# A change to a kernel

A Trainium2 kernel in raw Bass. Each change is traced through the code before it is run; then its result is given, and at the end why.

## The inputs

From the reference program:

~~~python
D_MODEL = 1024
BATCH = 1
SEQ = 256
DEPTH = 2
N_MEM = 256
D_MIX = D_MODEL
HGRN_DK = 128
HGRN_DV = 128
HGRN_WIDTH = D_MIX // 2
HGRN_HEADS = HGRN_WIDTH // HGRN_DV
HGRN_KW = HGRN_HEADS * HGRN_DK
FOX_DH = 64
FOX_WIDTH = D_MIX - HGRN_WIDTH
FOX_HEADS = FOX_WIDTH // FOX_DH
CHUNK = 64
Q_BLOCK = 128
D_FF = 2816
CROSS_HEADS = 4
CROSS_DH = D_MODEL // CROSS_HEADS
EPS = 1e-6
N_IN = 2 * HGRN_KW + 2 * HGRN_WIDTH + 3 * FOX_WIDTH + FOX_HEADS
HEAD_DIM = 64
ROPE_THETA = 500000.0
ROT_DIMS = HEAD_DIM // 4
NORM_EPS = 1e-6
MASK_BIG = 1e30
NSA_HEADS = 8
NSA_KV_GROUPS = 2
NSA_HPG = NSA_HEADS // NSA_KV_GROUPS
CMP_LEN = 32
CMP_STRIDE = 16
CMP_HIDDEN = 2 * HEAD_DIM
SEL_LEN = 64
SEL_TOPN = 16
SEL_LOCAL = 2
WIN_LEN = 512
DIL_HEADS = 8
DIL_PAIRS = ((128, 1), (512, 4), (2048, 16))
MLA_HEADS = 16
MLA_Q_RANK = 256
MLA_KV_RANK = 128
MLA_NOPE = 64
MLA_ROPE = 32
MLA_V = 64
NSA_Q_W = NSA_HEADS * HEAD_DIM
NSA_KV_W = NSA_KV_GROUPS * HEAD_DIM
NSA_GATE_W = 3 * NSA_HEADS
def setup_inputs(seed=0):
    out = dict(first_inputs(seed))
    for name, value in second_inputs(seed + 1).items():
        if name != "x":
            out[name + "_2"] = value
    return out
def setup_inputs(seed=0):
    import zlib
    import numpy as np
    out = dict(_drawn_inputs(seed))
    spreads = {}
    factors = {'cross_norm': 7.37,
     'mem_norm': 4.362,
     'ffn1_norm_2': 4.638,
     'ffn2_norm_2': 5.34,
     'mix_norm_2': 5.552,
     'nsa_cmp_pos_k_2': 8.0,
     'mla_q_norm_2': 8.0,
     'mla_kv_norm_2': 8.0,
     'final_norm_2': 8.08,
     'nsa_cmp_pos_v_2': 2.952}
    for name, (base, spread) in spreads.items():
        noise = np.random.default_rng([zlib.crc32(name.encode()), seed]).standard_normal(out[name].shape)
        drawn = base * np.exp(spread * noise) if base else spread * noise
        out[name] = jnp.asarray(drawn.astype(out[name].dtype))
    for name, factor in factors.items():
        out[name] = (out[name] * factor).astype(out[name].dtype)
    return out
~~~

## The kernel

This version passes the check below. Parts that the changes do not touch are left out, as marked.

~~~python
import numpy as np
import concourse.bass as bass
from concourse import mybir
F32 = mybir.dt.float32
F32R = mybir.dt.float32r
ALU = mybir.AluOpType
ACTF = mybir.ActivationFunctionType
AX = mybir.AxisListType
P = 128
D = 1024
S = 256
NT = S // P
KT = D // P
# ... lines 14 to 19 left out
HEADS_F, DH_F = 8, 64
CH = 16
BL = 64
# ... lines 23 to 34 left out
SLOT = KT * 512
ACC, GU = (0, 1, 2, 3), ((4, 5), (6, 7))
def shape_constants():
# ... lines 38 to 41 left out
    count = np.zeros((S, S), int)
# ... lines 43 to 77 left out
class Signal:
    counting = True
    def __init__(self, nc, name, by=1):
        self.sem, self.by = nc.alloc_semaphore(name), by
        self.value, self.raised = {}, 0
    def __getitem__(self, key):
        return self.sem, self.value.get(key, 0) if Signal.counting else self.value[key]
    def tick(self, key):
        self.raised += self.by
        if Signal.counting:
            assert key not in self.value, key
            self.value[key] = self.raised
        assert self.value[key] == self.raised, key
        return self.sem, self.by
# ... lines 92 to 105 left out
def carve(arena, limit):
    at = [0]
# ... lines 108 to 116 left out
    take.at = at
    return take
def program(nc, a, c, out):
    def sb(name, shape):
        return nc.alloc_sbuf_tensor(name, shape, F32)
    psum = nc.alloc_psum_tensor("psum", [P, 8, 512], F32)
# ... lines 123 to 126 left out
    ident = sb("ident", [P, P])
# ... lines 128 to 134 left out
    ARENA = 26 * 1024 + 256
# ... lines 136 to 142 left out
    arena, arena_r = place("arena", [P, ARENA])
    hT, heads_hi = place("heads_hi", [P, KT, S])
    final_gain, heads_lo = place("heads_lo", [P, KT, S])
    hat, hat_r = place("hat", [P, NT, D])
    gate, _ = place("gate", [P, 2, S])
    hidden, _ = place("hidden", [P, 2, S])
    _, piece_room = place("piece_room", [P, 3, KT * P], back=NT * D + 4 * S)
    ring, ring_r = place("ring", [P, 2, SLOT])
# ... lines 151 to 158 left out
    def signal(name, by=1):
        signals.append(Signal(nc, name, by))
        return signals[-1]
    x_in, mem_in, setup_in = signal("x_in", 16), signal("mem_in", 16), signal("setup_in", 16)
    mix_in, wide_in, stored = signal("mix_in", 16), signal("wide_in", 16), signal("stored", 16)
    ring_in = [signal(f"ring_in{s}", 16) for s in range(2)]
    gu_in = [signal(f"gu_in{s}", 16) for s in range(2)]
    dn_in = [signal(f"dn_in{s}", 16) for s in range(2)]
    x_new, squared, mean_square, rms, hat_done = (signal(n) for n in ("x_new", "squared", "mean_square", "rms", "hat_done"))
    turned, h_hi, h_lo, h_act, h_dve = (signal(n) for n in ("turned", "h_hi", "h_lo", "h_act", "h_dve"))
    gu_hi, gu_lo, dn_hi, dn_lo = (signal(n) for n in ("gu_hi", "gu_lo", "dn_hi", "dn_lo"))
    gu_done, gu_cross, gu_sum, dn_done = signal("gu_done"), signal("gu_cross"), signal("gu_sum"), signal("dn_done")
    gated, combined, hid_hi_done, hid_lo_done = (signal(n) for n in ("gated", "combined", "hid_hi", "hid_lo"))
    product, product_out = signal("product"), signal("product_out")
    mem_ready, mem_turned, mem_T = signal("mem_ready"), signal("mem_turned"), signal("mem_T")
    setup_pe, setup_act, setup_dve, setup_pool = (signal(f"setup_{n}") for n in ("pe", "act", "dve", "pool"))
    gates_act, gates_dve, keys_done, zeroed, head_rms = (signal(n) for n in ("gates_act", "gates_dve", "keys_done", "zeroed", "head_rms"))
    spread, spread_relu, spread_exp, spread_q, spread_sum = (signal(n) for n in ("spread", "spread_relu", "spread_exp", "spread_q", "spread_sum"))
    picked, diag_sum, diag_done = (signal(n) for n in ("picked", "diag_sum", "diag_done"))
    lin_scored, lin_added, lin_summed, lin_out = (signal(n) for n in ("lin_scored", "lin_added", "lin_summed", "lin_out"))
    oh_act, oh_done, fox_z, fox_u, fox_c = (signal(n) for n in ("oh_act", "oh_done", "fox_z", "fox_u", "fox_c"))
    scored, masked, biased, exped, summed, gate_in, scaled = (signal(n) for n in ("scored", "masked", "biased", "exped", "summed", "gate_in", "scaled"))
    prob_turned, prob_T, weighed = signal("prob_turned"), signal("prob_T"), signal("weighed")
# ... lines 182 to 187 stand in the diff
    even_pe, even_pos, even_gate, even_sig, even_hid = (signal(f"even_{n}") for n in ("pe", "pos", "gate", "sig", "hid"))
    even_kv, even_pc, even_exp = (signal(f"even_{n}") for n in ("kv", "pc", "exp"))
    mla_pe, kr_in = signal("mla_pe"), signal("kr_in")
    latent_sq, latent_mean, latent_rms, latent_hat, latent_act, latent_dve = (signal(f"latent_{n}") for n in ("sq", "mean", "rms", "hat", "act", "dve"))
    turn, cycle, emptied_by = [0], [8], [None] * 8
    def bank(PE, emptied, b=None):
        if b is None:
            b = turn[0] % cycle[0]
            turn[0] += 1
        if emptied_by[b]:
            PE.wait_ge(*emptied_by[b])
        emptied_by[b] = emptied
        return b
    FFN_NORM = (0, 3, 4, 7, 9, 11, 12, 14)
    MIX_NORM = lambda l: 4 * l + 1
    CROSS_NORM = lambda l: 4 * l + 2
    END1, EVEN_NORM, MLA_NORM, END2 = 8, 10, 13, 15
    gain_of = {}
    for l in range(DEPTH):
        for n, g in ((4 * l, 0), (4 * l + 1, 1), (4 * l + 2, 2), (4 * l + 3, 4)):
            gain_of[n] = lambda k, g=g, l=l: gains[:, g, l, k:k + 1]
        for n, g in ((FFN_NORM[4 + 2 * l], 5), ((EVEN_NORM, MLA_NORM)[l], 6), (FFN_NORM[5 + 2 * l], 7)):
            gain_of[n] = lambda k, g=g, l=l: gains[:, g, l, k:k + 1]
    ffn_w = [tuple(a[f"ffn{n}_w_{part}"][l] for part in ("gate", "up", "down")) for l in range(DEPTH) for n in (1, 2)]
    ffn_w += [tuple(a[f"ffn{n}_w_{part}_2"][l] for part in ("gate", "up", "down")) for l in range(DEPTH) for n in (1, 2)]
    def act_square(ACT, n, i, half):
        ACT.wait_ge(*(x_in["x"] if n == 0 else x_new[n, i, half]))
        if i > 0:
            ACT.wait_ge(*squared[n, i - 1, half])
        ACT.activation(squares_junk[half], x[:, i, half * 512:(half + 1) * 512], ACTF.Square, scale=float(D) ** -0.5,
                       accum_out=stat[:, 2 * i + half:2 * i + half + 1]).then_inc(*squared.tick((n, i, half)))
# ... lines 219 to 221 left out
    def dve_norm(DVE, n, i):
        r = stat[:, 4 + i:5 + i]
        DVE.wait_ge(*squared[n, i, 1])
# ... lines 225 to 227 left out
        DVE.tensor_scalar(hat[:, i, :], x[:, i, :], r, None, ALU.mult).then_inc(*hat_done.tick((n, i)))
    def pool_norm(POOL, n):
        for i in range(NT):
            r = stat[:, 4 + i:5 + i]
            POOL.wait_ge(*mean_square[n, i])
            POOL.tensor_tensor(r, r, power[:, 0:1], ALU.pow).then_inc(*rms.tick((n, i)))
    def pe_turn(PE, n, emptied):
        for k0 in range(0, KT, 4):
            PE.wait_ge(*hat_done[n, 0])
            banks = [bank(PE, emptied(k)) for k in range(k0, k0 + 4)]
            for k, b in zip(range(k0, k0 + 4), banks):
                PE.transpose(psum[:, b, 0:P], hat[:, 0, k * P:(k + 1) * P], ident[:, :])
            PE.wait_ge(*hat_done[n, 1])
            for k, b in zip(range(k0, k0 + 4), banks):
                PE.transpose(psum[:, b, P:S], hat[:, 1, k * P:(k + 1) * P], ident[:, :]).then_inc(*turned.tick((n, k)))
            turned_at.update({(n, k): b for k, b in zip(range(k0, k0 + 4), banks)})
    turned_at, product_at, misc_at, out_at, heads_at, score_at = {}, {}, {}, {}, {}, {}
    prob_at, mem_at, rot_at, diag_at, lin_at = {}, {}, {}, {}, {}
    def act_parts(ACT, n, hi):
        for k in range(KT):
            ACT.wait_ge(*turned[n, k])
            ACT.activation(hi[:, k, :], psum[:, turned_at[n, k], 0:S], ACTF.Copy,
                           scale=gain_of[n](k)).then_inc(*h_hi.tick((n, k)))
    def dve_parts(DVE, n, hi, lo):
        for k in range(KT):
            DVE.wait_ge(*h_hi[n, k])
            DVE.scalar_tensor_tensor(lo[:, k, :], psum[:, turned_at[n, k], 0:S], gain_of[n](k), hi[:, k, :].bitcast(F32),
                                     ALU.mult, ALU.subtract).then_inc(*h_lo.tick((n, k)))
    def act_plain(ACT, n):
        for k in range(0, KT, 2):
            ACT.wait_ge(*turned[n, k])
            ACT.activation(hT[:, k, :], psum[:, turned_at[n, k], 0:S], ACTF.Copy,
                           scale=gain_of[n](k)).then_inc(*h_act.tick((n, k)))
    def dve_plain(DVE, n):
        for k in range(1, KT, 2):
            DVE.wait_ge(*turned[n, k])
            DVE.tensor_scalar(hT[:, k, :], psum[:, turned_at[n, k], 0:S], gain_of[n](k), None,
                              ALU.mult).then_inc(*h_dve.tick((n, k)))
    def plain_done(n, k):
        return (h_act if k % 2 == 0 else h_dve)[n, k]
# ... lines 268 to 272 left out
    def weights(name, k, n, of=None):
        return (of or ring)[:, slot_of[name], 0:k * n].rearrange("p (k n) -> p k n", k=k)
    def sp_load(SP, name, src, emptied=None):
        if emptied:
            SP.wait_ge(*emptied)
        SP.dma_start(weights(name, src.shape[1], src.shape[2]), src).then_inc(*ring_in[slot_of[name]].tick(name))
    def loaded(name):
        return ring_in[slot_of[name]][name]
    take = carve(arena_r, ARENA)
# ... lines 282 to 286 left out
    take = carve(arena, ARENA)
# ... lines 288 to 311 left out
    def sp_ffn(SP, f, before_end=None):
# ... lines 313 to 321 left out
    def act_gu_hi(ACT, f, b, j):
        s = b % 2
        ACT.wait_ge(*gu_in[s][f, b, 1])
        ACT.activation(gu_hi_t[:, s, j, :], flat(gu_w[:, s, j, :, :]), ACTF.Copy).then_inc(*gu_hi.tick((f, b, j)))
    def dve_gu_lo(DVE, f, b, j):
        s = b % 2
        DVE.wait_ge(*gu_hi[f, b, j])
        DVE.tensor_tensor(gu_lo_t[:, s, j, :], flat(gu_w[:, s, j, :, :]), gu_hi_t[:, s, j, :].bitcast(F32),
                          ALU.subtract).then_inc(*gu_lo.tick((f, b, j)))
    def act_dn_hi(ACT, f, b):
        s = b % 2
        ACT.wait_ge(*dn_in[s][f, b])
        ACT.activation(dn_hi_t[:, s, :], dn_w[:, s, :], ACTF.Copy).then_inc(*dn_hi.tick((f, b)))
    def dve_dn_lo(DVE, f, b):
        s = b % 2
        DVE.wait_ge(*dn_hi[f, b])
        DVE.tensor_tensor(dn_lo_t[:, s, :], dn_w[:, s, :], dn_hi_t[:, s, :].bitcast(F32),
                          ALU.subtract).then_inc(*dn_lo.tick((f, b)))
# ... lines 340 to 349 left out
    def pe_ffn(PE, f):
# ... lines 351 to 353 left out
        for b in range(FB):
            s = b % 2
            for j in range(2):
                g = bank(PE, gu_sum[f, b], GU[s][j])
                PE.wait_ge(*(gu_hi if b == 0 else gu_lo)[f, b, j])
                for k in range(KT):
                    if b == 0 and j == 0:
                        PE.wait_ge(*h_lo[n, k])
# ... lines 362 to 390 left out
    def act_ffn(ACT, f):
# ... lines 392 to 396 left out
        for b in range(FB):
            s = b % 2
            ACT.wait_ge(*gu_done[f, b])
            ACT.activation(cross_t[:, s, :, :], psum[:, GU[s][0]:GU[s][1] + 1, S:2 * S], ACTF.Copy).then_inc(*gu_cross.tick((f, b)))
# ... lines 401 to 405 left out
            ACT.activation(hid_hi_t[:, s, :], hidden[:, s, :], ACTF.Copy).then_inc(*hid_hi_done.tick((f, b)))
# ... lines 407 to 414 left out
    def dve_ffn(DVE, f):
# ... lines 416 to 420 left out
        for b in range(FB):
# ... lines 422 to 430 left out
            DVE.tensor_tensor(hid_lo_t[:, s, :], hidden[:, s, :], hid_hi_t[:, s, :].bitcast(F32),
                              ALU.subtract).then_inc(*hid_lo_done.tick((f, b)))
# ... lines 433 to 454 left out
    def out_chunk(st, ch, of=None):
        return weights(out_load(st, ch // 2), KT, 512, of)[:, (ch % 2) * kc:(ch % 2 + 1) * kc, :]
    def act_out_hi(ACT, st, at, ch):
        ACT.wait_ge(*loaded(out_load(st, ch // 2)))
        ACT.activation(out_hi_part(at, ch), out_chunk(st, ch), ACTF.Copy).then_inc(*out_hi.tick((st, ch)))
    def dve_out_lo(DVE, st, at, ch):
        DVE.wait_ge(*out_hi[st, ch])
        DVE.tensor_tensor(out_chunk(st, ch, ring_r), out_chunk(st, ch), out_hi_part(at, ch).bitcast(F32),
                          ALU.subtract).then_inc(*out_lo.tick((st, ch)))
# ... lines 464 to 485 left out
    def dve_out(DVE, st, n, next_ffn=None):
# ... lines 487 to 497 left out
    def head_hi(st, k, n=1):
        at = heads_lo[:, 4 + k:4 + k + n, :] if st == "even" and k < 4 else heads_hi[:, k:k + n, :]
        return flat(at)
    def head_lo(st, k, n=1):
        at = heads_hi[:, k - 4:k - 4 + n, :] if st == "even" and k >= 4 else heads_lo[:, k:k + n, :]
        return flat(at)
    def act_store(ACT, st, k, n, ready, gain=1.0):
        ACT.wait_ge(*ready)
        ACT.activation(head_hi(st, k, n), psum[:, heads_at[st, k], 0:n * S], ACTF.Copy, scale=gain).then_inc(*store_hi.tick((st, k)))
    def dve_store(DVE, st, k, n, gain=1.0):
        DVE.wait_ge(*store_hi[st, k])
        DVE.scalar_tensor_tensor(head_lo(st, k, n), psum[:, heads_at[st, k], 0:n * S], gain, head_hi(st, k, n).bitcast(F32),
                                 ALU.mult, ALU.subtract).then_inc(*store_lo.tick((st, k)))
# ... lines 511 to 517 left out
        for i, (at, w) in enumerate(SEGS):
# ... lines 519 to 545 left out
    def dve_pair_diag(DVE, A, s, room, gate=None):
# ... lines 547 to 557 left out
        DVE.tensor_tensor(room["diag"].rearrange("p e i n -> p (e i) n"), ident[:, :].unsqueeze(1).to_broadcast([P, 2 * NT, P]),
                          bc(inv, 2 * NT, P), ALU.mult).then_inc(*scaled.tick((A, s)))
# ... lines 560 to 563 left out
        for o, i, at in ((0, 0, 0), (P, 1, P), (S, 1, 2 * P)):
# ... lines 565 to 568 left out
    def act_pair_T(ACT, A, s, room):
# ... lines 570 to 572 left out
        ACT.activation(room["pT"][:, s % 2], psum[:, 4:6, 0:W_PAIR], ACTF.Copy).then_inc(*prob_T.tick((A, s)))
    def pe_pair_weigh(PE, A, s, room, tile, v, first=True, last=True, more=None, b=6):
# ... lines 575 to 587 left out
    def pe_project_T(PE, key, w, c0, m, src, emptied, norm=None, n_k=KT, b=None):
        b = product_at[key] = bank(PE, emptied, b)
        for k in range(n_k):
            if norm is not None:
                PE.wait_ge(*plain_done(norm, k))
            t = PE.matmul(psum[0:m, b, 0:S], w[:, k, c0:c0 + m], src[:, k, :], start=(k == 0), stop=(k == n_k - 1))
        t.then_inc(*product.tick(key))
    def pe_project_N(PE, key, w, c0, n, i, src, emptied, norm=None, b=None):
        b = product_at[key] = bank(PE, emptied, b)
        for k in range(KT):
            if norm is not None:
                PE.wait_ge(*plain_done(norm, k))
            t = PE.matmul(psum[:, b, 0:n], src[:, k, i * P:(i + 1) * P], w[:, k, c0:c0 + n], start=(k == 0), stop=(k == KT - 1))
        t.then_inc(*product.tick(key))
    def act_product(ACT, key, dst, m, n, fn=ACTF.Copy):
        ACT.wait_ge(*product[key])
        ACT.activation(dst, psum[0:m, product_at[key], 0:n], fn).then_inc(*product_out.tick(key))
    def pe_mem_turn(PE, l):
        PE.wait_ge(*mem_ready["hat"])
        for kt in range(KT):
# ... lines 608 to 610 left out
            t.then_inc(*mem_turned.tick((l, kt)))
    def act_mem_T(ACT, l):
        for kt in range(KT):
            ACT.wait_ge(*mem_turned[l, kt])
            ACT.activation(memT[:, kt, :], psum[:, mem_at[l, kt], 0:S], ACTF.Copy,
                           scale=gains[:, 3, l, kt:kt + 1]).then_inc(*mem_T.tick((l, kt)))
    def pe_mem_k(PE, l, n):
        w = (l, f"wk{n // 4}")
        PE.wait_ge(*mem_T[l, KT - 1])
        PE.wait_ge(*loaded(w))
        pe_project_T(PE, (l, "mk", n), weights(w, KT, 512), (n % 4) * P, P, memT, product_out[l, "mk", n])
    def pe_mem_v(PE, l, n, b=None):
        w = (l, f"wv{n // 2}")
        PE.wait_ge(*loaded(w))
        pe_project_N(PE, (l, "mv", n), weights(w, KT, 512), 0, 512, n % 2, memT, product_out[l, "mv", n], b=b)
    def act_mem_k(ACT, l, n):
        act_product(ACT, (l, "mk", n), mem_k[:, n, :], P, S)
    def act_mem_v(ACT, l, n):
        act_product(ACT, (l, "mv", n), mem_v[:, n % 2, (n // 2) * 512:(n // 2 + 1) * 512], P, 512)
    take = carve(arena, ARENA)
    hy_q, hy_k, t1 = (take(HEADS_H, S) for _ in range(3))
    MIX_PARTS = take.at[0]
    t2, q1, q2 = (take(HEADS_H, S) for _ in range(3))
    early = take(4 * HEADS_H * S)
    hy_z, hy_u, hy_m, hy_d = (early[:, n * HEADS_H * S:(n + 1) * HEADS_H * S].rearrange("p (h s) -> p h s", h=HEADS_H) for n in range(4))
    xds = early.rearrange("p (r c t s) -> p r c t s", r=2, t=CH, s=CH)
    g0 = take(HEADS_H, S + 1)
# ... lines 638 to 647 stand in the diff
    by_head = lambda ap: ap.rearrange("p i (h n) -> p (i h) n", n=P)
    qf, kf = take(HEADS_F // 2, S), take(HEADS_F // 2, S)
    vf = take(NT, 512)
    pick = take(512)
    hy_mask = take(NT, S)
    fz, fu, fc = (take(S)[0:HEADS_F, :] for _ in range(3))
    fox_at = take.at[0]
    take(S + 8)
    fm_parts, fox_pick = arena_r[0:104, fox_at:fox_at + S], arena_r[0:104, fox_at + S:fox_at + S + 8]
    fox_take = carve(arena, ARENA)
    fox_take.at[0] = fox_room_at
# ... lines 659 to 661 left out
    W_IN_AT = {"q": 0, "z": 512, "vh": 1024, "hg": 1536, "qf": 2048, "kf": 2560, "vf": 3072, "fg": 3584}
    JOBS = [("vf", 0), ("vf", 1)] + [(part, j) for part in ("qf", "kf") for j in range(4)] + [("fg", 0)]
    JOBS += [("mk", n) for n in range(4, 8)]
    jobs_at, rest = [], list(JOBS)
    for n in range(len(SPREAD)):
        take_n = -(-len(rest) // (len(SPREAD) - n))
        jobs_at.append(rest[:take_n])
        rest = rest[take_n:]
    def sp_hybrid(SP, l):
        f = 2 * l
        w_in = by_rows(a["w_in"][l])
        half = lambda name, h: by_rows(a[name][l])[:, :, h * 512:(h + 1) * 512]
        part = lambda name, n=512: w_in[:, :, W_IN_AT[name]:W_IN_AT[name] + n]
# ... lines 675 to 681 stand in the diff
        sp_load(SP, (l, "qf"), part("qf"), product[l, "vh", 1])
        sp_load(SP, (l, "kf"), part("kf"), product[l, "vf", 1])
        sp_load(SP, (l, "fg"), part("fg", HEADS_F), product[l, "qf", 3])
        sp_load(SP, (l, "wk1"), half("cross_wk", 1), product[l, "kf", 3])
        sp_load(SP, (l, "wv0"), half("cross_wv", 0), product[l, "fg", 0])
        sp_load(SP, (l, "wo0"), half("w_out", 0), product[l, "mk", 7])
        sp_load(SP, (l, "wo1"), half("w_out", 1), product[l, "mv", 1])
        sp_load(SP, (l, "wv1"), half("cross_wv", 1), out_done[("mix", l), 1, 1])
        sp_load(SP, (l, "wq0"), half("cross_wq", 0), out_done[("mix", l), 3, 1])
        sp_load(SP, (l, "wq1"), half("cross_wq", 1), product[l, "mv", 3])
        sp_load(SP, (l, "co0"), half("cross_wo", 0), product[l, "cq", 3])
        sp_load(SP, (l, "co1"), half("cross_wo", 1), product[l, "cq", 7])
        sp_ffn_start(SP, f + 1, weighed[("cross", l), CROSS_HEADS - 1])
        sp_ffn_split(SP, f + 1, 0)
    def pe_job(PE, l, part, j):
        n = MIX_NORM(l)
        if part == "mk":
            return pe_mem_k(PE, l, j)
        if part == "mv":
            return pe_mem_v(PE, l, j)
        if j == 0:
# ... lines 703 to 721 stand in the diff
            if step < len(SPREAD):
                for part, j in jobs_at[step]:
                    pe_job(PE, l, part, j)
                pe_diagonal_sums(PE, l, step)
            if step % 2 == 0 and step > 0:
                pe_linear_scores(PE, l, step // 2 - 1)
            if step % 2 == 1 and step > 2:
                pe_linear_sums(PE, l, step // 2 - 1)
        cycle[0] = 8
        n_pairs = HEADS_F // 2
        weigh = lambda j: pe_pair_weigh(PE, st, j, fox_room, 4 + j, lambda e, kt: vf[:, kt, (2 * j + e) * HD:(2 * j + e + 1) * HD], b=6 + j % 2)
        PE.wait_ge(*fox_c[l, "lo"])
        PE.wait_ge(*product_out[l, "kf", 3])
# ... lines 735 to 760 left out
    def pe_linear_scores(PE, l, h):
# ... lines 762 to 772 left out
        for cc in range(4):
            kt, r = cc // 2, (cc % 2) * BL
# ... lines 775 to 780 left out
    def pe_linear_sums(PE, l, h, b=None):
        dst, vs = aT[:, h % 2, :], slice(h * P, (h + 1) * P)
        PE.wait_ge(*lin_added[l, h])
        PE.wait_ge(*product_out[l, "vh", 1])
# ... lines 785 to 789 left out
    def pe_linear_heads(PE, l):
        st = ("mix", l)
        PE.wait_ge(*oh_done[l, "scaled"])
        for k in range(0, HEADS_H, 2):
            b = heads_at[st, k] = bank(PE, store_lo[st, k], 6 + k // 2)
            for e in range(2):
                for i in range(NT):
                    t = PE.transpose(psum[:, b, e * S + i * P:e * S + (i + 1) * P], oh[:, i, (k + e) * P:(k + e + 1) * P], ident[:, :])
            t.then_inc(*heads_turned.tick((l, k)))
    def act_job(ACT, l, part, j):
        if part == "mk":
            act_mem_k(ACT, l, j)
        elif part == "mv":
            act_mem_v(ACT, l, j)
        elif part == "fg":
            ACT.wait_ge(*fox_z[l])
            ACT.activation(fu, fz, ACTF.Abs).then_inc(*fox_u.tick((l, "abs")))
            ACT.wait_ge(*fox_u[l, "abs"])
            ACT.activation(fu, fu, ACTF.Exp, scale=-1.0).then_inc(*fox_u.tick((l, "exp")))
            ACT.wait_ge(*fox_u[l, "exp"])
            ACT.activation(fu, fu, ACTF.Ln, bias=1.0).then_inc(*fox_u.tick((l, "ln")))
        elif part in ("vf", "vh", "hg"):
            act_product(ACT, (l, part, j), {"vf": vf, "vh": vh, "hg": hg}[part][:, j, :], P, 512, ACTF.Silu if part == "hg" else ACTF.Copy)
        else:
            act_product(ACT, (l, part, j), {"z": hy_z, "q": hy_q, "qf": qf, "kf": kf}[part][:, j, :], P, S,
                        ACTF.Silu if part == "q" else ACTF.Copy)
    def act_hybrid(ACT, l):
# ... lines 817 to 826 stand in the diff
        ACT.wait_ge(*gates_act[l, "abs"])
        ACT.activation(flat(hy_u), flat(hy_u), ACTF.Exp, scale=-1.0).then_inc(*gates_act.tick((l, "exp")))
        ACT.wait_ge(*gates_dve[l, "d"])
        ACT.activation(flat(q1), flat(hy_d), ACTF.Ln).then_inc(*gates_act.tick((l, "ln_d")))
        for j in range(4):
            act_job(ACT, l, "q", j)
        ACT.wait_ge(*gates_dve[l, "forget"])
        ACT.activation(flat(t2), flat(t1), ACTF.Ln).then_inc(*gates_act.tick((l, "ln_f")))
        for j in range(2):
            act_job(ACT, l, "hg", j)
        for dst, key in ((q1, "q1"), (q2, "q2")):
            ACT.wait_ge(*gates_dve[l, key])
            ACT.activation(flat(dst), flat(dst), ACTF.Exp).then_inc(*gates_act.tick((l, key)))
        for I in range(1, BL // CH):
            ACT.wait_ge(*gates_dve[l, "k1", I])
            for h in range(HEADS_H):
                t = ACT.activation(k1[:, h, :, I, 0:CH * I], k1[:, h, :, I, 0:CH * I], ACTF.Exp)
            t.then_inc(*gates_act.tick((l, "k1", I)))
        ACT.wait_ge(*gates_dve[l, "k2"])
        ACT.activation(flat(k2), flat(k2), ACTF.Exp).then_inc(*gates_act.tick((l, "k2")))
        for j in range(2):
            act_job(ACT, l, "vh", j)
# ... lines 849 to 881 left out
    def act_linear_out(ACT, l, h):
        ACT.wait_ge(*lin_summed[l, h])
        ACT.activation(oh[:, :, h * P:(h + 1) * P], psum[:, lin_at[l, h, "out"], 0:S].rearrange("p (i n) -> p i n", i=NT),
                       ACTF.Copy).then_inc(*lin_out.tick((l, h)))
    def act_diagonal(ACT, l, s):
        xd = xds[:, s % 2]
        ACT.wait_ge(*spread[l, s])
        ACT.activation(flat(xd), flat(xd), ACTF.Relu, scale=-1.0).then_inc(*spread_relu.tick((l, s)))
        ACT.wait_ge(*spread_relu[l, s])
        ACT.activation(flat(xd), flat(xd), ACTF.Exp, scale=-1.0).then_inc(*spread_exp.tick((l, s)))
    def dve_fox_logit(DVE, l):
        DVE.wait_ge(*product[l, "fg", 0])
        DVE.tensor_scalar(fz, psum[0:HEADS_F, product_at[l, "fg", 0], 0:S], fox_bias[:, l:l + 1], None, ALU.add).then_inc(*fox_z.tick(l))
    def dve_fox_gate(DVE, l):
        DVE.wait_ge(*fox_z[l])
        DVE.wait_ge(*fox_u[l, "ln"])
        DVE.scalar_tensor_tensor(fz, fz, 0.0, fu, ALU.min, ALU.subtract).then_inc(*fox_c.tick((l, "log")))
        DVE.wait_ge(*fox_c[l, "log"])
        DVE.tensor_tensor_scan(fc, ones[0:HEADS_F, 0:S], fz, 0.0, ALU.mult, ALU.add).then_inc(*fox_c.tick((l, "sum")))
# ... lines 901 to 914 left out
    def dve_gates(DVE, l):
        oml = bc(lower[:, 1, l, :], HEADS_H, S)
        DVE.wait_ge(*product_out[l, "z", 3])
# ... lines 918 to 927 left out
    def dve_log_forget(DVE, l):
# ... lines 929 to 936 left out
        DVE.tensor_tensor(flat(t1), flat(hy_u), flat(t1), ALU.subtract).then_inc(*gates_dve.tick((l, "f3")))
# ... lines 938 to 944 left out
        DVE.tensor_tensor(flat(hy_z), flat(hy_z), flat(q1), ALU.subtract).then_inc(*gates_dve.tick((l, "z_ln")))
# ... lines 946 to 955 left out
        DVE.tensor_tensor(t2, g0[:, :, 1:S + 1], hy_z, ALU.subtract).then_inc(*gates_dve.tick((l, "gk")))
    def dve_decayed(DVE, l):
        for dst, n, key in ((q1, CH, "q1"), (q2, BL, "q2")):
            v4 = lambda ap: ap.rearrange("p h (c t) -> p h c t", t=n)
            DVE.tensor_tensor(v4(dst), v4(g0[:, :, 1:S + 1]), bc(g0[:, :, 0:S:n], HEADS_H, S // n, n),
                              ALU.subtract).then_inc(*gates_dve.tick((l, key)))
        gk = g0[:, :, 1:S + 1].rearrange("p h (c s) -> p h c s", s=BL)
        kk = hy_k.rearrange("p h (c s) -> p h c s", s=BL)
        for I in range(1, BL // CH):
            n = CH * I
            DVE.tensor_tensor(k1[:, :, :, I, 0:n], bc(g0[:, :, n:S:BL], HEADS_H, S // BL, n), gk[:, :, :, 0:n],
                              ALU.subtract).then_inc(*gates_dve.tick((l, "k1", I)))
        for cc, at in ((1, 0), (2, 64), (3, 192)):
# ... lines 969 to 972 left out
        DVE.wait_ge(*product_out[l, "q", 3])
# ... lines 974 to 976 left out
        for I in range(1, BL // CH):
            n = CH * I
            DVE.tensor_tensor(k1[:, :, :, I, 0:n], k1[:, :, :, I, 0:n], kk[:, :, :, 0:n], ALU.mult)
        for cc, at in ((1, 0), (2, 64), (3, 192)):
            n = BL * cc
            t = DVE.tensor_tensor(k2[:, :, at:at + n], k2[:, :, at:at + n], hy_k[:, :, 0:n], ALU.mult)
        t.then_inc(*keys_done.tick(l))
    def dve_diagonal(DVE, l, s):
# ... lines 985 to 992 left out
        DVE.tensor_tensor(xds[:, s % 2], gq, gk, ALU.subtract).then_inc(*spread.tick((l, s)))
    def dve_diagonal_pick(DVE, l, s):
# ... lines 995 to 997 left out
            DVE.wait_ge(*mix_in[l, "mask"])
        DVE.tensor_tensor(dtmp, psum[:, diag_at[l, s], :], pick, ALU.mult).then_inc(*picked.tick((l, s)))
        DVE.wait_ge(*picked[l, s])
        DVE.tensor_reduce(dsum, dtmp.rearrange("p (t s) -> p t s", s=CH), AX.X, ALU.add).then_inc(*diag_sum.tick((l, s)))
        DVE.wait_ge(*diag_sum[l, s])
        for j in range(4):
            o = T * S + 32 * j
            t = DVE.tensor_copy(diag[32 * j:32 * j + 32, h % 2, o:o + 32], dsum[32 * j:32 * j + 32, :])
# ... lines 1006 to 1012 stand in the diff
        dve_diagonal(DVE, l, 0)
        for step in range(len(SPREAD) + 1):
            if step + 1 < len(SPREAD):
                dve_diagonal(DVE, l, step + 1)
            if 1 <= step <= len(SPREAD):
                dve_diagonal_pick(DVE, l, step - 1)
            if step < len(SPREAD):
                h, T = SPREAD[step]
# ... lines 1021 to 1027 left out
            if step % 2 == 0 and step > 0:
                h = step // 2 - 1
                dst, dg, ps = aT[:, h % 2, :], diag[:, h % 2, :], psum[:, lin_at[l, h], :]
# ... lines 1031 to 1047 left out
        DVE.tensor_tensor(oh, oh, hg, ALU.mult).then_inc(*oh_done.tick((l, "gated")))
# ... lines 1049 to 1051 left out
        n_pairs = HEADS_F // 2
# ... lines 1053 to 1058 left out
            if step <= n_pairs:
                dve_pair_diag(DVE, st, step - 1, fox_room)
            if step >= 2:
                dve_store(DVE, st, 4 + step - 2, 1)
            if step == n_pairs:
                dve_out_lo(DVE, st, MIX_PARTS, 1)
        for ch in (2, 3):
            dve_out_lo(DVE, st, MIX_PARTS, ch)
        dve_out(DVE, st, CROSS_NORM(l))
# ... lines 1068 to 1075 stand in the diff
        pool_norm(POOL, CROSS_NORM(l))
    take = carve(arena, OUT_PARTS)
    cross_qT = take(KT, S)
    cross_p, cross_pT, cross_diag = take(CROSS_HEADS, 2 * S), take(2, 2 * S), take(NT, P)
    cross_mx, cross_nb, cross_sums, cross_inv = (take(CROSS_HEADS, NT) for _ in range(4))
    CROSS_SCALE = float(CROSS_DH) ** -0.5
    PIECES = 2 * KT // 2
    CROSS_HEADS_AT = (0, 1, 6, 7)
    def cross_piece(l, p, of):
        return weights((l, f"wq{p // 4}"), KT, 512, of)[:, :, (p % 4) * P:(p % 4 + 1) * P]
    def piece_hi(p):
        return piece_room[:, (p + 2) % 3, :].rearrange("p (k n) -> p k n", k=KT)
    def act_piece(ACT, l, p):
        if p < PIECES:
            ACT.wait_ge(*loaded((l, f"wq{p // 4}")))
            if p >= 3:
                ACT.wait_ge(*product[l, "cq", p - 3])
            else:
                ACT.wait_ge(*(turned[CROSS_NORM(l), KT - 1] if p > 0 else squared[CROSS_NORM(l), 1, 1]))
            ACT.activation(piece_hi(p), cross_piece(l, p, ring), ACTF.Copy).then_inc(*cq_hi.tick((l, p)))
    def dve_piece(DVE, l, p):
        if p < PIECES:
            DVE.wait_ge(*cq_hi[l, p])
            DVE.tensor_tensor(cross_piece(l, p, ring_r), cross_piece(l, p, ring), piece_hi(p).bitcast(F32),
                              ALU.subtract).then_inc(*cq_lo.tick((l, p)))
# ... lines 1101 to 1121 left out
    def pe_cross_query(PE, l, p):
# ... lines 1123 to 1125 left out
        for ps, (w, h) in enumerate(((piece_hi(p), heads_hi), (piece_hi(p), heads_lo), (cross_piece(l, p, ring_r), heads_hi))):
            for k in range(KT):
                if p == 0 and ps == 0:
                    PE.wait_ge(*h_lo[n, k])
                t = PE.matmul(psum[:, b, 0:S], w[:, k, :], h[:, k, :], start=(ps == 0 and k == 0), stop=(ps == 2 and k == KT - 1))
        t.then_inc(*product.tick((l, "cq", p)))
    def pe_cross_scores(PE, l, h):
        st = ("cross", l)
        PE.wait_ge(*product_out[l, "cq", 2 * h + 1])
# ... lines 1135 to 1144 left out
        for kt in range(NT):
# ... lines 1146 to 1166 left out
    def act_cross_T(ACT, l, h):
# ... lines 1168 to 1171 left out
        ACT.activation(cross_pT[:, h % 2, :], psum[:, prob_at[st, h], :], ACTF.Copy).then_inc(*prob_T.tick((st, h)))
# ... lines 1173 to 1241 left out
    def act_rotate(ACT, key, rows, ready, room):
        ACT.wait_ge(*ready)
        ACT.activation(room[0:rows, 0, :], psum[0:rows, product_at[key], 0:S], ACTF.Copy).then_inc(*rot_raw.tick(key))
    def pe_rotate(PE, key, rows, room, swap, b=None):
        b = rot_at[key] = bank(PE, rot_part[key], b)
        PE.wait_ge(*rot_raw[key])
        PE.matmul(psum[0:rows, b, 0:S], swap, room[0:rows, 0, :], start=True, stop=True).then_inc(*rot_swapped.tick(key))
    def dve_rotate(DVE, key, rows, room, dst, cos, sin):
        DVE.wait_ge(*rot_raw[key])
        DVE.tensor_tensor(dst, room[0:rows, 0, :], cos, ALU.mult)
        DVE.wait_ge(*rot_swapped[key])
        DVE.tensor_tensor(room[0:rows, 1, :], psum[0:rows, rot_at[key], 0:S], sin, ALU.mult).then_inc(*rot_part.tick(key))
        DVE.wait_ge(*rot_part[key])
        DVE.tensor_tensor(dst, dst, room[0:rows, 1, :], ALU.add).then_inc(*rot_done.tick(key))
    take = carve(arena, OUT_PARTS)
# ... lines 1257 to 1308 left out
    def act_ev_piece(ACT, p):
        ACT.wait_ge(*ev_loaded(p))
        if p >= 3:
            ACT.wait_ge(*product[ev_key(p - 3)])
        else:
            ACT.wait_ge(*(turned[EVEN_NORM, KT - 1] if p > 0 else squared[EVEN_NORM, 1, 1]))
        ACT.activation(piece_hi(p), ev_weight(p, ring, arena), ACTF.Copy).then_inc(*ev_hi.tick(p))
    def dve_ev_piece(DVE, p):
        DVE.wait_ge(*ev_hi[p])
        DVE.tensor_tensor(ev_weight(p, ring_r, arena_r), ev_weight(p, ring, arena), piece_hi(p).bitcast(F32),
                          ALU.subtract).then_inc(*ev_lo.tick(p))
    def act_ev_tokens(ACT):
        for k in range(KT):
            ACT.wait_ge(*plain_done(EVEN_NORM, k))
        ACT.activation(ev_parts[:, 0, :, :], hT[:, :, :], ACTF.Copy).then_inc(*ev_hi.tick("tokens"))
    def dve_ev_tokens(DVE):
        DVE.wait_ge(*ev_hi["tokens"])
        DVE.tensor_tensor(ev_parts[:, 1, :, :], hT[:, :, :], ev_parts[:, 0, :, :].bitcast(F32), ALU.subtract).then_inc(*ev_lo.tick("tokens"))
    def ev_passes(p):
        w_hi, w_lo = piece_hi(p), ev_weight(p, ring_r, arena_r)
        return [(w[:, k, :], ev_parts[:, c, k, :], n) for n, (w, c) in enumerate(((w_hi, 0), (w_hi, 1), (w_lo, 0))) for k in range(KT)]
    def pe_ev_split(PE, name, j, emptied, b=None, between=None):
        p = EV_SPLIT.index((name, j))
        key = ev_key(p)
# ... lines 1333 to 1341 left out
        t.then_inc(*product.tick(key))
    def sp_even(SP):
# ... lines 1344 to 1356 left out
        SP.wait_ge(*product["even", "vs", 1])
# ... lines 1358 to 1378 left out
    def pe_even_rotated(PE, name, j, load, c0, last=None):
        key = "even", name, j
        if j == 0:
            PE.wait_ge(*loaded(("even", load[0])))
# ... lines 1383 to 1385 left out
    def pe_even(PE):
# ... lines 1387 to 1392 left out
        for j in range(2):
            b = misc_at["pos", j] = bank(PE, even_pos[j])
            PE.transpose(psum[:, b, 0:CMP_LEN], posr[0:CMP_LEN, j, :], ident[0:CMP_LEN, 0:CMP_LEN]).then_inc(*even_pe.tick(("pos", j)))
# ... lines 1396 to 1454 left out
    def pe_even_later(PE, m):
        name, j = EV_LATER[m]
        if name == "vb":
            if j == 0:
                PE.wait_ge(*loaded(("even", "vb")))
# ... lines 1460 to 1474 left out
    def pe_even_weigh(PE, u):
        j, br = EV_STEPS[u]
        if u == 0:
            PE.wait_ge(*product_out["even", "vw", 1])
            PE.wait_ge(*even_kv["vcn"])
            PE.wait_ge(*pc_T[3])
        if u == 8:
            PE.wait_ge(*product_out["even", "vb", 1])
# ... lines 1483 to 1493 left out
    def act_even(ACT):
# ... lines 1495 to 1512 left out
        for i in range(NT):
            ACT.activation(ev_gates[:, i, :], psum[:, product_at["even", "vw", i], P:P + 24], ACTF.Exp, scale=-1.0).then_inc(*even_gate.tick(i))
# ... lines 1515 to 1528 left out
        for h2 in range(4):
            ACT.wait_ge(*even_pe["pcT", h2])
            ACT.activation(flat(pcT[0:NCMP, 2 * h2:2 * h2 + 2, :]), psum[0:NCMP, misc_at["pcT", h2], :], ACTF.Copy).then_inc(*pc_T.tick(h2))
# ... lines 1532 to 1577 left out
    def dve_even(DVE):
# ... lines 1579 to 1626 left out
        DVE.tensor_tensor(pc, pc, bc(pcs, NT * 8, NCMP), ALU.subtract).then_inc(*even_pc.tick(("less", 0)))
# ... lines 1628 to 1669 left out
    take = carve(arena, OUT_PARTS)
# ... lines 1671 to 1698 left out
    def pe_mla_rope(PE, g):
# ... lines 1700 to 1704 left out
        t.then_inc(*product.tick(("mla", "rope", g)))
    def pe_mla_kq(PE, s):
# ... lines 1707 to 1711 left out
        t.then_inc(*product.tick(("mla", "kq", s)))
    def pe_mla_v(PE, half):
        for i in range(NT):
            b = product_at["mla", "v", half, i] = bank(PE, product_out["mla", "v", half, i], 2 + 2 * half + i)
            v0 = MLA_H * MLA_NOPE + half * 512
            PE.matmul(psum[:, b, :], cT[:, 2, i * P:(i + 1) * P], wkv[:, v0:v0 + 512], start=True, stop=True).then_inc(*product.tick(("mla", "v", half, i)))
    def pe_mla(PE):
        n = MLA_NORM
        pe_turn(PE, n, lambda k: plain_done(n, k))
        PE.wait_ge(*loaded(("mla", "in")))
# ... lines 1722 to 1728 left out
        for k, b in enumerate(banks):
            misc_at["latent", k] = b
            PE.transpose(psum[:, b, P:S], ch_hat[:, 1, k * P:(k + 1) * P], ident[:, :]).then_inc(*mla_pe.tick(("latent", k)))
# ... lines 1732 to 1738 left out
        PE.wait_ge(*loaded(("mla", "uq")))
        PE.wait_ge(*latent_done(2))
        PE.wait_ge(*latent_done(1))
        for step in range(-3, ML_PAIRS + 1):
# ... lines 1743 to 1745 left out
            if 0 <= s < ML_PAIRS:
                PE.wait_ge(*product_out["mla", "kq", s])
# ... lines 1748 to 1763 left out
    def pe_mla_weigh(PE, s):
        if s == 0:
            PE.wait_ge(*product_out["mla", "v", 1, 1])
        pe_pair_weigh(PE, "mla", s, mla_room, s, lambda e, kt: vn[:, kt, (2 * s + e) * HD:(2 * s + e + 1) * HD])
    def act_mla(ACT):
# ... lines 1769 to 1773 left out
        ACT.wait_ge(*product_out["mla", "in", 1])
# ... lines 1775 to 1778 left out
        for k in (0, 2):
            ACT.wait_ge(*mla_pe["latent", k])
            ACT.activation(cT[:, k, :], psum[:, misc_at["latent", k], 0:S], ACTF.Copy, scale=small[:, 10 + k:11 + k]).then_inc(*latent_act.tick(k))
# ... lines 1782 to 1837 left out
    def pool_mla(POOL):
        POOL.wait_ge(*latent_mean[0])
        POOL.tensor_tensor(stat[:, 32:36], stat[:, 32:36], power[:, 0:4], ALU.pow).then_inc(*latent_rms.tick(0))
# ... lines 1841 to 1845 left out
    def sp_setup(SP):
        SP.dma_start(x[:, :, :], a["x"][0].rearrange("(i p) d -> p i d", p=P)).then_inc(*x_in.tick("x"))
        SP.dma_start(ident[:, :], c["ident"]).then_inc(*setup_in.tick("ident"))
# ... lines 1849 to 1856 left out
    def pe_setup(PE):
        PE.wait_ge(*setup_in["fox_bias", DEPTH - 1])
        b = misc_at["gains"] = bank(PE, setup_act["gains"])
        PE.transpose(psum[:, b, 0:P], gr, ident[:, :]).then_inc(*setup_pe.tick("gains"))
        b = misc_at["small"] = bank(PE, setup_dve["small"])
        PE.transpose(psum[:, b, 0:13], sm[0:13], ident[0:13, 0:13]).then_inc(*setup_pe.tick("small"))
    def act_setup(ACT):
# ... lines 1864 to 1871 left out
        ACT.activation(gains[:, :, :, :].rearrange("p n l k -> p (n l k)"), psum[:, misc_at["gains"], 0:P],
                       ACTF.Copy).then_inc(*setup_act.tick("gains"))
# ... lines 1874 to 1877 left out
    def dve_setup(DVE):
# ... lines 1879 to 1885 left out
        t.then_inc(*mem_ready.tick("hat"))
# ... lines 1887 to 1892 left out
        DVE.tensor_tensor(e1, small[:, 6:10], mxv, ALU.subtract).then_inc(*setup_dve.tick("less"))
# ... lines 1894 to 1902 left out
        DVE.tensor_tensor(lower[:, 0, 0, :], e0, e0, ALU.subtract).then_inc(*setup_dve.tick("lb0"))
        DVE.wait_ge(*setup_dve["lb0"])
        DVE.tensor_tensor(lower[:, 0, 1, :], e1, e0, ALU.subtract).then_inc(*setup_dve.tick("lb"))
# ... lines 1906 to 1911 left out
    def pool_setup(POOL):
        POOL.memset(ones[:, :], 1.0)
        POOL.memset(power[:, :], -0.5).then_inc(*setup_pool.tick("power"))
        POOL.wait_ge(*setup_pool["power"])
        pool_norm(POOL, 0)
        POOL.wait_ge(*setup_dve["mem"])
        POOL.tensor_tensor(stat[:, 16:18], stat[:, 16:18], power[:, 0:2], ALU.pow).then_inc(*setup_pool.tick("mem"))
# ... lines 1919 to 1921 left out
    def dve_end(DVE, name, n):
        DVE.wait_ge(*hat_done[n, NT - 1])
        DVE.wait_ge(*wide_in[name])
        for i in range(NT):
            for half in range(2):
                cs = slice(half * 512, (half + 1) * 512)
                DVE.tensor_tensor(x[:, i, cs], hat[:, i, cs], wide[:, cs], ALU.mult).then_inc(*x_new.tick((n + 1, i, half)))
# ... lines 1929 to 2055 left out
~~~

## The check

Each version is built for the chip and then run in the instruction-level simulator with its race detector on. The run must end, and the outputs must be finite and agree with the reference within bounds. A version can fail by a data race, a semaphore race, a deadlock, NaN or inf, wrong values, a read of memory that it has not written, or a refusal by the build. The simulator fills memory that was never written with NaN and refuses most reads of bytes that still belong to an earlier tile.

## Change 1, to the kernel above

~~~diff
--- before.py
+++ after.py
@@ -182,6 +182,8 @@
     heads_turned, store_hi, store_lo = signal("heads_turned"), signal("store_hi"), signal("store_lo")
     out_hi, out_lo, out_done = (signal(n) for n in ("out_hi", "out_lo", "out_done"))
     cq_hi, cq_lo = signal("cq_hi"), signal("cq_lo")
+    zq_hi, zq_lo, h_plain = signal("zq_hi"), signal("zq_lo"), signal("h_plain")
+    q_in = [signal(f"q_in{h}", 16) for h in range(2)]
     ev_hi, ev_lo, qa_in = signal("ev_hi"), signal("ev_lo"), signal("qa_in", 16)
     rot_raw, rot_swapped, rot_part, rot_done = (signal(n) for n in ("rot_raw", "rot_swapped", "rot_part", "rot_done"))
     doubled, cut, pc_T = signal("doubled"), signal("cut"), signal("pc_T")
@@ -638,10 +640,12 @@
     fox_room_at = take.at[0]
     k1 = take(HEADS_H, S // BL, BL // CH, BL)
     take(32)
+    zq_tokens_lo = arena_r[:, take.at[0]:take.at[0] + KT * S].rearrange("p (k n) -> p k n", k=KT)
     k2 = take(HEADS_H, 384)
     diag = take(2, 512)
     aT = take(2, 512)
     dtmp, dsum = take(512), take(32)
+    zq_rooms = arena_r[:, take.at[0]:take.at[0] + 5 * KT * P].rearrange("p (m k n) -> p m k n", m=5, k=KT)
     vh, hg = (take(NT, 512) for _ in range(2))
     oh = flat(t1).rearrange("p (i n) -> p i n", i=NT)
     oh_sq = t2.rearrange("p (i h) n -> p i (h n)", i=NT)
@@ -675,7 +679,10 @@
         SP.wait_ge(*dn_done[f, FB - 1, 1])
         SP.dma_start(pick, c["pick"]).then_inc(*mix_in.tick((l, "pick")))
         SP.dma_start(hy_mask, c["causal"]).then_inc(*mix_in.tick((l, "mask")))
-        sp_load(SP, (l, "q"), part("q"), product[l, "mk", 3])
+        for h in range(2):
+            SP.wait_ge(*product[l, "mk", 2 * h + 1])
+            SP.dma_start(weights((l, "q"), KT, 512)[:, :, h * 256:(h + 1) * 256],
+                         part("q")[:, :, h * 256:(h + 1) * 256]).then_inc(*q_in[h].tick(l))
         sp_load(SP, (l, "hg"), part("hg"), product[l, "z", 3])
         sp_load(SP, (l, "vh"), part("vh"), product[l, "q", 3])
         sp_load(SP, (l, "vf"), part("vf"), product[l, "hg", 1])
@@ -703,19 +710,79 @@
             PE.wait_ge(*loaded((l, part)))
         emptied = fox_z[l] if part == "fg" else product_out[l, part, j]
         if part in ("vf", "vh", "hg"):
-            pe_project_N(PE, (l, part, j), weights((l, part), KT, 512), 0, 512, j, hT, emptied, n)
+            pe_project_N(PE, (l, part, j), weights((l, part), KT, 512), 0, 512, j, hT, emptied)
         elif part == "fg":
-            pe_project_T(PE, (l, part, j), weights((l, part), KT, HEADS_F), 0, HEADS_F, hT, emptied, n)
+            pe_project_T(PE, (l, part, j), weights((l, part), KT, HEADS_F), 0, HEADS_F, hT, emptied)
         else:
-            pe_project_T(PE, (l, part, j), weights((l, part), KT, 512), j * P, P, hT, emptied, n)
+            pe_project_T(PE, (l, part, j), weights((l, part), KT, 512), j * P, P, hT, emptied)
+    ZQ = [(part, j) for part in ("z", "q") for j in range(4)]
+    def zq_hi_part(p):
+        return zq_rooms[:, p] if p < 5 else piece_room[:, (p + 2) % 3 if p == 7 else p - 4, :].rearrange("p (k n) -> p k n", k=KT)
+    def zq_weight(l, p, of):
+        part, j = ZQ[p]
+        return weights((l, part), KT, 512, of)[:, :, j * P:(j + 1) * P]
+    def act_zq(ACT, l, p):
+        part, j = ZQ[p]
+        n = MIX_NORM(l)
+        ACT.wait_ge(*(loaded((l, "z")) if part == "z" else q_in[j // 2][l]))
+        if p in (5, 6):
+            ACT.wait_ge(*squared[n, 1, 1])
+        elif p == 7:
+            ACT.wait_ge(*turned[n, KT - 1])
+        ACT.activation(zq_hi_part(p), zq_weight(l, p, ring), ACTF.Copy).then_inc(*zq_hi.tick((l, p)))
+    def dve_zq(DVE, l, p):
+        DVE.wait_ge(*zq_hi[l, p])
+        DVE.tensor_tensor(zq_weight(l, p, ring_r), zq_weight(l, p, ring), zq_hi_part(p).bitcast(F32),
+                          ALU.subtract).then_inc(*zq_lo.tick((l, p)))
+    def pe_zq(PE, l, p):
+        key, n = (l,) + ZQ[p], MIX_NORM(l)
+        PE.wait_ge(*zq_lo[l, p])
+        b = product_at[key] = bank(PE, product_out[key])
+        w_hi, w_lo = zq_hi_part(p), zq_weight(l, p, ring_r)
+        for m, (w, h) in enumerate(((w_hi, heads_lo), (w_hi, zq_tokens_lo), (w_lo, heads_lo))):
+            for k in range(KT):
+                if p == 0:
+                    PE.wait_ge(*(h_hi if m == 0 else h_lo)[n, k])
+                t = PE.matmul(psum[:, b, 0:S], w[:, k, :], h[:, k, :], start=(m == 0 and k == 0), stop=(m == 2 and k == KT - 1))
+        t.then_inc(*product.tick(key))
+    def turned_tile(n, k):
+        return psum[:, turned_at[n, k], k // 4 * S:(k // 4 + 1) * S]
+    def pe_turn_pairs(PE, n):
+        PE.wait_ge(*hat_done[n, 0])
+        for k in range(4):
+            turned_at[n, k] = turned_at[n, k + 4] = bank(PE, h_plain[n, k + 4])
+        for i in range(NT):
+            PE.wait_ge(*hat_done[n, i])
+            for k in range(4):
+                for kt in (k, k + 4):
+                    t = PE.transpose(turned_tile(n, kt)[:, i * P:(i + 1) * P], hat[:, i, kt * P:(kt + 1) * P], ident[:, :])
+                if i == NT - 1:
+                    t.then_inc(*turned.tick((n, k + 4)))
+    def act_zq_tokens(ACT, n):
+        for k in range(KT):
+            ACT.wait_ge(*(turned[n, k + 4] if k < 4 else h_lo[n, k - 4]))
+            ACT.activation(heads_lo[:, k, :], turned_tile(n, k), ACTF.Copy, scale=gain_of[n](k)).then_inc(*h_hi.tick((n, k)))
+    def dve_zq_tokens(DVE, n):
+        for k in range(KT):
+            DVE.wait_ge(*h_hi[n, k])
+            DVE.scalar_tensor_tensor(zq_tokens_lo[:, k, :], turned_tile(n, k), gain_of[n](k), heads_lo[:, k, :].bitcast(F32),
+                                     ALU.mult, ALU.subtract).then_inc(*h_lo.tick((n, k)))
+    def act_hybrid_plain(ACT, n):
+        for k in range(KT):
+            ACT.wait_ge(*h_lo[n, k % 4 + 4])
+            ACT.activation(hT[:, k, :], turned_tile(n, k), ACTF.Copy, scale=gain_of[n](k)).then_inc(*h_plain.tick((n, k)))
     def pe_hybrid(PE, l):
         st, n = ("mix", l), MIX_NORM(l)
         pe_mem_turn(PE, l)
-        for j in range(4):
+        for j in range(3):
             pe_mem_k(PE, l, j)
-        pe_turn(PE, n, lambda k: plain_done(n, k))
-        for part, count in (("z", 4), ("q", 4), ("hg", 2), ("vh", 2)):
-            for j in range(count):
+        pe_turn_pairs(PE, n)
+        pe_mem_k(PE, l, 3)
+        for p in range(len(ZQ)):
+            pe_zq(PE, l, p)
+        PE.wait_ge(*h_plain[n, KT - 1])
+        for part in ("hg", "vh"):
+            for j in range(2):
                 pe_job(PE, l, part, j)
         cycle[0] = 4
         for step in range(len(SPREAD) + 1):
@@ -817,10 +884,20 @@
         st, n, f = ("mix", l), MIX_NORM(l), 2 * l
         ACT.wait_ge(*dn_done[f, FB - 1, 1])
         act_mem_T(ACT, l)
-        for j in range(4):
+        for p in range(4):
+            act_zq(ACT, l, p)
+        for j in range(3):
             act_mem_k(ACT, l, j)
-        act_plain(ACT, n)
-        for j in range(4):
+        act_zq_tokens(ACT, n)
+        for p in (4, 5):
+            act_zq(ACT, l, p)
+        act_mem_k(ACT, l, 3)
+        act_hybrid_plain(ACT, n)
+        for j in range(2):
+            act_job(ACT, l, "z", j)
+        for p in (6, 7):
+            act_zq(ACT, l, p)
+        for j in range(2, 4):
             act_job(ACT, l, "z", j)
         ACT.wait_ge(*product_out[l, "z", 3])
         ACT.activation(flat(hy_u), flat(hy_z), ACTF.Abs).then_inc(*gates_act.tick((l, "abs")))
@@ -1006,7 +1083,11 @@
         t.then_inc(*diag_done.tick((l, s)))
     def dve_hybrid(DVE, l):
         st, n = ("mix", l), MIX_NORM(l)
-        dve_plain(DVE, n)
+        for p in range(4):
+            dve_zq(DVE, l, p)
+        dve_zq_tokens(DVE, n)
+        for p in range(4, 8):
+            dve_zq(DVE, l, p)
         dve_gates(DVE, l)
         dve_log_forget(DVE, l)
         dve_decayed(DVE, l)
@@ -1068,8 +1149,10 @@
     def pool_hybrid(POOL, l):
         st, n = ("mix", l), MIX_NORM(l)
         POOL.wait_ge(*dn_done[2 * l, FB - 1, 1])
-        for v in (k1, diag, aT):
+        for v in (k1, aT):
             POOL.memset(v, 0.0)
+        POOL.wait_ge(*product[l, "q", 3])
+        POOL.memset(diag, 0.0)
         POOL.memset(g0[:, :, 0:1], 0.0).then_inc(*zeroed.tick(l))
         POOL.wait_ge(*oh_done[l, "mean"])
         POOL.tensor_tensor(stat[:, 8:16], stat[:, 8:16], power[:, 0:8], ALU.pow).then_inc(*head_rms.tick(l))
~~~

### Trace

1. Hunks in order.
- Signals: `zq_hi`, `zq_lo`, `h_plain` and two DMA signals `q_in` are added.
- Arena: views `zq_tokens_lo` (over `k2` and part of `diag`) and `zq_rooms` (from `vh` on) are added.
- `sp_hybrid`: the q weights arrive in two column halves on `q_in[h]`, off `ring_in`.
- `pe_job`: the norm waits are dropped. New helpers compute z and q in three F32R passes and turn the tokens into four shared banks.
- `pe_hybrid`, `act_hybrid`, `dve_hybrid`: new orders.
- `pool_hybrid`: the `diag` and `g0` memsets move behind `product[l, "q", 3]`.

2. Arena offsets in floats, with four heads. `hy_q`, `hy_k`, `t1` end at 3072, `t2`, `q1`, `q2` at 6144, `early` at 10240 and `g0` (4 x 257) at 11268. `k1` (4 x 4 x 4 x 64) ends at 15364, and `take(32)` at 15396. `zq_tokens_lo` is 15396 to 17444. `k2` ends at 16932, `diag` at 17956, `aT` at 18980, `dtmp` and `dsum` at 19524. `zq_rooms` is 19524 to 24644. `vh` and `hg` end at 21572, `qf` and `kf` at 23620, `vf` at 24644. `pick` starts at 24644, exactly where the rooms end. `fox_at` ends at 26700 against 26880, unchanged. The early memsets of `k1` and `aT`, and the DMAs of `pick` and `hy_mask`, miss both views.

3. Do the Pool memset of `diag` or the DVE writes to `k2` hit tokens that PE still reads? Pool now waits `product[l, "q", 3]`, raised by the last reading matmul. The `k2` subtraction stands before `DVE.wait_ge(*product_out[l, "q", 3])`, so that wait does not cover it. It works on `g0`, which needs the log of the forget gate in `t2`. ACT issues that `ln_f` only after all four q jobs, each of which waited for its product. The exact DVE wait is in left-out lines, yet `gk` is formed from `t2`, so the wait behind that data dependence likely carries the order.

4. Can reuse of the rooms race? Rooms 0 to 3 are written after `ACT.wait_ge(*dn_done[f, FB - 1, 1])`, once the FFN products are done. ACT writes `hg` (rooms 1 and 2) and `vh` (room 0) after its z and q jobs waited for their products. `qf`, `kf` and `vf` come later still, past room 4's reader, product q0. DVE's read of a room precedes `zq_lo`, which PE waits for.

5. `piece_room` has `back=NT*D+4*S`, that is 3072 floats: parts 0 and 1 are `hat` rows 0 and 1, part 2 is `gate` plus `hidden`. The index gives p=5 part 1, p=6 part 2, p=7 part 0. Piece 5 therefore overwrites `hat[:, 1]` while, besides `q_in[0]`, its own wait is only `squared[n, 1, 1]`. Is PE still transposing it? `act_zq(5)` stands after `act_zq_tokens`, whose trips k=0 to 3 wait `turned[n, 4]` to `turned[n, 7]`. The last is raised by the final transpose of `hat[:, 1]`. The weak local wait is covered by ACT's earlier waits. Piece 6 is behind the squares, piece 7 behind `turned[n, 7]`.

6. Weight halves. Keys mk0 and mk1 use columns 0 to 255 of `wk0`, mk2 and mk3 use 256 to 511. The h=0 DMA waits mk1 and writes 0:256; h=1 waits mk3 and writes 256:512. Both names have 512-column rows, so columns line up. q0 and q1 wait `q_in[0]`, q2 and q3 `q_in[1]`, with `j // 2`. DVE's in-place lo of q0 touches columns 0:128 only, while mk3 may be running on 384:512.

7. Semaphores. Each `q_in[h]` has one DMA per layer, 16 then 32, so no two DMAs in flight can fill one count, the hazard the Trainium skill's DMA page warns of. `ring_in` loses the q tick; the later `vh` load waits product q3, which follows the observed `q_in` counts through ACT, DVE and PE. No printed line still waits `loaded((l, "q"))`. About 110 named signals plus five stay under the 256 on the core, of which some are reserved.

8. PSUM rotation relative to its start: `mem_turn` uses +0 to +7, mk0 to mk2 +0 to +2, the turned pairs +3 to +6, mk3 +7. z0, z1, z2 take +0 to +2 after mk0 to mk2 are copied out. z3 takes +3 after `h_plain[n, 4]`; q0, q1, q2 take +4 to +6 after `h_plain` 5 to 7; q3 takes +7 after mk3. Plain reads run k=0 to 7, so `h_plain[n, k + 4]` is the last read of pair bank k. The total drops from 32 turns to 28, and `bank` keeps its emptied record for whichever bank is chosen.

9. Bank conflict in a pair? Tokens k and k+4 share a bank, and the Trainium skill's PSUM page says even two reads by ACT and DVE collide there. ACT k=4 waits `h_lo[n, 0]`; DVE k=4 then waits `h_hi[n, 4]`. In the middle, ACT k=5 reads pair 1 after `h_lo[n, 1]` while DVE reads pair 0. Plain k=0 waits `h_lo[n, 4]` and k=7 waits `h_lo[n, 7]`, so each pair's DVE readers are finished. ACT k=0 starts only after `turned[n, 4]`, raised by pair 0's last transpose, while PE writes pair 1. Transposes never accumulate here, so clearing bits in a shared bank loses no sum.

10. Deadlock walk. ACT: mem_T, pieces 0 to 3 (z load), mk0 to mk2, tokens, pieces 4 and 5 (DMA behind mk1), mk3, plain, z0, z1, pieces 6 and 7 (DMA behind mk3), z2, z3. PE: mk0 to mk2, pairs, mk3, z0 on. mk3 needs bank +7 freed by mem_T and nothing from the pieces. z0 needs h_hi, h_lo and `zq_lo` 0; z3 needs `h_plain` 4, before ACT asks for z0. DVE: lo 0 to 3, tokens, lo 4 to 7, then gates on z3. Its lo 6 waits ACT piece 6, which needs z1, whose `zq_lo` is already raised. Pool's `zeroed` depends on q3, and q3 needs nothing from the gates. No cycle.

11. Operands and values. `heads_lo`, `zq_tokens_lo`, rooms and `ring_r` are F32R views written by ACT or DVE under those views before any matmul. The passes are hi·hi, hi·lo, lo·hi, with start at m=0,k=0 and stop at m=2,k=7. For p=0, PE waits every h_hi in pass 0 and every h_lo in pass 1, covering later p. Any earlier PE readers of `heads_lo` had ended by dn_done. `hT` aliases `heads_hi`, not `heads_lo`, so plain writes do not disturb the passes.

12. Dropped waits: `pe_job` had `plain_done` per k. `PE.wait_ge(*h_plain[n, KT - 1])` stands before hg, and ACT raises that signal in k order, so hg, vh and all later jobs read a complete `hT`. The z and q products never read `hT`.

13. Weighing: no certain fault appears. The riskiest access is piece 5 over `hat[:, 1]`, closed by `ACT.wait_ge(*(turned[n, k + 4] if k < 4 else h_lo[n, k - 4]))` earlier on ACT. Next is the `k2` overlay, closed through `ln_f` behind the q jobs. Residual risk lies in left-out waits on old `MIX_NORM` keys. The forecast is a pass.

Verdict before the run: it passes the check (chance of passing: 84 in 100).

### Result

The version passed the check. It also gave the right result on a Trainium2 chip.

## Why change 1 passed

A near version failed with a data race:

~~~text
PsumBankConflict: PSUM bank conflict (core 0): DVE READ(psum) and the earlier Activation READ(psum) both use PSUM bank 7, partitions 0-31, and nothing orders them: the earlier instruction is Activation instruction #171 and engine DVE is only synchronized with Activation instructions through #170.
Prior Instruction I-13823 : ACT Activation wait:S[turned]>=9 out=[dt.float32r@heads_lo_r_54_set+256:[[2048, 128], [1, 256]]] in=[dt.float32@psum_set+3840:[[4096, 128], [1, 256]], 0, dt.float32@gains_set+17:[[128, 128], [1, 1]], 0] func=ActivationFunctionType.Copy  update:S[h_hi]++1
[cut]
~~~

From that version to this one:

~~~diff
--- before.py
+++ after.py
@@ -747,20 +747,19 @@
         t.then_inc(*product.tick(key))
     def turned_tile(n, k):
-        return psum[:, turned_at[n, k], k % 2 * S:(k % 2 + 1) * S]
+        return psum[:, turned_at[n, k], k // 4 * S:(k // 4 + 1) * S]
     def pe_turn_pairs(PE, n):
         PE.wait_ge(*hat_done[n, 0])
-        for k in range(KT):
-            if k % 2 == 0:
-                b = bank(PE, h_plain[n, k + 1])
-            turned_at[n, k] = b
+        for k in range(4):
+            turned_at[n, k] = turned_at[n, k + 4] = bank(PE, h_plain[n, k + 4])
         for i in range(NT):
             PE.wait_ge(*hat_done[n, i])
-            for k in range(KT):
-                t = PE.transpose(turned_tile(n, k)[:, i * P:(i + 1) * P], hat[:, i, k * P:(k + 1) * P], ident[:, :])
-                if i == NT - 1 and k % 2 == 1:
-                    t.then_inc(*turned.tick((n, k)))
+            for k in range(4):
+                for kt in (k, k + 4):
+                    t = PE.transpose(turned_tile(n, kt)[:, i * P:(i + 1) * P], hat[:, i, kt * P:(kt + 1) * P], ident[:, :])
+                if i == NT - 1:
+                    t.then_inc(*turned.tick((n, k + 4)))
     def act_zq_tokens(ACT, n):
         for k in range(KT):
-            ACT.wait_ge(*turned[n, k // 2 * 2 + 1])
+            ACT.wait_ge(*(turned[n, k + 4] if k < 4 else h_lo[n, k - 4]))
             ACT.activation(heads_lo[:, k, :], turned_tile(n, k), ACTF.Copy, scale=gain_of[n](k)).then_inc(*h_hi.tick((n, k)))
     def dve_zq_tokens(DVE, n):
@@ -771,5 +770,5 @@
     def act_hybrid_plain(ACT, n):
         for k in range(KT):
-            ACT.wait_ge(*h_lo[n, k])
+            ACT.wait_ge(*h_lo[n, k % 4 + 4])
             ACT.activation(hT[:, k, :], turned_tile(n, k), ACTF.Copy, scale=gain_of[n](k)).then_inc(*h_plain.tick((n, k)))
     def pe_hybrid(PE, l):
~~~

The easiest place to break it is the four PSUM banks that each hold two turned tiles, read by both ACT and DVE. The message supplies the checker's rule: two unordered reads of one bank and one 32-partition quadrant by different engines are a conflict. The Trainium skill's PSUM page says that on the chip two such reads collide when they happen at the same time.

In the near version, neighbouring tiles shared a bank through `k % 2 * S`. ACT waited `turned[n, k // 2 * 2 + 1]`, which orders it only behind PE. The message shows ACT reading `psum_set+3840`, which is bank 7 at column 256, and writing `heads_lo_r_54_set+256`. That is tile 1. The DVE read is likely tile 0 in the same bank, ordered only behind the previous ACT instruction, #170.

Here tiles k and k+4 share a bank. ACT's read of tile k+4 waits `h_lo[n, k - 4]` as written for its own index, so DVE has finished the first tile of that bank. DVE reads a tile only after its `h_hi`. While DVE reads tile 0, ACT may read tile 1, which is in another bank. In the plain pass, `h_lo[n, k % 4 + 4]` places every ACT read behind DVE's last read of that bank. PE's transposes are closed by `turned[n, k + 4]`, raised after both tiles of the bank are complete.

The trace in hindsight. The forecast was right, and step 9 decides it: it names the ACT and DVE read hazard and the `h_lo` waits that close it.

Step 3 is false in "`gk` is formed from `t2`". The printed line ticking `"gk"` writes `t2` from `g0[:, :, 1:S + 1]` and `hy_z`. The link from `t2` to `g0` is in left-out lines.

Step 4 is false in "`hg` (rooms 1 and 2)". `hg` is 20548 to 21572, exactly room 1.

Step 8's "`mem_turn` uses +0 to +7" rests on left-out lines, as do step 3's order and step 11's claim about earlier readers of `heads_lo`. The simulator pass settles those doubts for the checker, as it does step 13's doubt about old `MIX_NORM` waits; the chip run shows a right result.

To carry over. When two turned tiles are packed into one PSUM bank that ACT and DVE both read, check for every ACT read that waits on one engine or the other order it against DVE's reads of the other tile in that bank, not only of the same tile.
